# A change to a kernel

A Trainium2 kernel in raw Bass. Each change is traced through the code before it is run; then its result is given, and at the end why.

## The inputs

From the reference program:

~~~python
D_MODEL = 1024
BATCH = 1
SEQ = 256
DEPTH = 2
DEC_BATCH = 8
DEC_SEQ = 1
PAST_LEN = 2048
PAGE_SIZE = 128
N_META = 16
EPS = 1e-6
N_EVEN = (DEPTH + 1) // 2
N_ODD = DEPTH // 2
D_POOL = D_MODEL // 2
POOL_WINDOWS = (2, 4, 8, 16)
N_POOL_GROUPS = len(POOL_WINDOWS)
POOL_GROUP = D_POOL // N_POOL_GROUPS
POOL_BUF = max(POOL_WINDOWS) - 1
D_SSM = D_MODEL - D_POOL
SSM_GROUP = 16
N_SSM_GROUPS = D_SSM // SSM_GROUP
SSM_STATE = 64
D_FF = 2816
GLA_HEADS = 4
GLA_DK = D_MODEL // 2 // GLA_HEADS
GLA_DV = D_MODEL // GLA_HEADS
GLA_KEY = GLA_HEADS * GLA_DK
GLA_VAL = GLA_HEADS * GLA_DV
GLA_GATE_RANK = 16
GLA_GATE_NORM = 16.0
GLA_CHUNK = 64
META_PAD = (-N_META) % GLA_CHUNK
N_EXPERTS = 8
TOP_K = 2
D_EXPERT = 896
kernel_name = "hybrid_pool_s5_gla_moe_step"
~~~

The reference program's inputs, by name, type and shape:

~~~text
x_prompt: float32 [1, 256, 1024]
x_sample: float32 [8, 1, 1024]
state_pool: float32 [1, 8, 15, 512]
state_s5_re: float32 [1, 8, 32, 64]
state_s5_im: float32 [1, 8, 32, 64]
state_gla: float32 [1, 8, 4, 128, 256]
meta_tokens: float32 [16, 1024]
norm_mix_e: float32 [1, 1024]
w_in_e: float32 [1, 1024, 1024]
w_pool: float32 [1, 4, 128, 128]
pool_scale: float32 [1, 512]
s5_a_re: float32 [1, 32, 64]
s5_a_im: float32 [1, 32, 64]
s5_log_dt: float32 [1, 32]
s5_b_re: float32 [1, 32, 64, 16]
s5_b_im: float32 [1, 32, 64, 16]
s5_c_re: float32 [1, 32, 16, 64]
s5_c_im: float32 [1, 32, 16, 64]
s5_d: float32 [1, 512]
w_glu: float32 [1, 512, 512]
b_glu: float32 [1, 512]
w_out_e: float32 [1, 1024, 1024]
norm_ffn_e: float32 [1, 1024]
ffn_w1: float32 [1, 1024, 2816]
ffn_w3: float32 [1, 1024, 2816]
ffn_w2: float32 [1, 2816, 1024]
norm_mix_o: float32 [1, 1024]
w_in_o: float32 [1, 1024, 3072]
w_gk1: float32 [1, 1024, 16]
w_gk2: float32 [1, 16, 512]
b_gk: float32 [1, 512]
gla_norm: float32 [1, 256]
w_out_o: float32 [1, 1024, 1024]
norm_ffn_o: float32 [1, 1024]
w_router: float32 [1, 1024, 8]
moe_w1: float32 [1, 8, 1024, 896]
moe_w3: float32 [1, 8, 1024, 896]
moe_w2: float32 [1, 8, 896, 1024]
norm_final: float32 [1024]
~~~

## The kernel

This version passes the check below. Parts that the changes do not touch are left out, as marked.

~~~python
import math
import concourse.bass as bass
from concourse import mybir
from contextlib import ExitStack
F32 = mybir.dt.float32
U32 = mybir.dt.uint32
ALU = mybir.AluOpType
ACT = mybir.ActivationFunctionType
AX = mybir.AxisListType
P = 128
D = 1024
DC = D // P
NPROMPT = 272
NSAMP = 8
T = NPROMPT + NSAMP
# ... lines 16 to 20 left out
FC = FF // P
H = 4
DV = 256
VC = DV // P
CH = 68
NCH = NPROMPT // CH
SUB = 17
NSUB = CH // SUB
MID = SUB // 2
NE = 8
EC = 896 // P
CAP = 128
EW = EC * P
HW = EW // 2
NRT = 3
RT = -(-T // NRT)
RT0 = [0, RT, T - RT]
# ... lines 38 to 43 stand in the diff
W_IN_E, W_GLU, W_OUT_E = 0, 4, 5
FFN_UP = W_OUT_E + 4
FFN_DOWN = FFN_UP + FC
W_IN_O = FFN_DOWN + FC * DC // UT
W_OUT_O = W_IN_O + 12
MOE = W_OUT_O + 4
DENSE_POOL, DENSE_GLU, DENSE_OUT, DENSE_DOWN, DENSE_IN_O, DENSE_OUT_O, DENSE_MOE = 8, 12, 16, 24, 32, 56, 64
# ... lines 51 to 54 left out
C_ID, C_ONE, C_MASK, C_IOTA = 0, 128, 256, 324
# ... lines 56 to 58 left out
NCST = C_SLOT + 1
# ... lines 60 to 64 left out
def build(nc, xT_d, vecs_d, cst_d, sel_d, s5p_d, h0_d, bblk_d, cblk_d, past_d, wpool_d, main_d,
          up_d, down_d, gk1_d, gk2_d, router_d, sgla_d,
          yT_d, poolp_d, pools_d, s5p_out, s5s_out, glap_d, glas_d):
    ctx = ExitStack()
    with ctx:
        def sb(name, shape, dt=F32):
            return ctx.enter_context(nc.sbuf_tensor(name, shape, dt))
        def sem(name):
            return ctx.enter_context(nc.semaphore(name))
        ring = sb("ring", [P, SLOTS, UNIT])
        xT = sb("xT", [P, DC, T])
        xn = sb("xn", [P, DC, T])
        sq = sb("sq", [P, DC, T])
        rstd = sb("rstd", [P, T])
        vecs = sb("vecs", [P, NVEC])
        cst = sb("cst", [P, NCST])
        ident = cst[:, C_ID:C_ID + P]
        ones = cst[:, C_ONE:C_ONE + P]
        W = 22400
        work = sb("work", [P, W])
        at = [0]
        def region(*shape, rows=P):
            n = int(math.prod(shape))
            v = work[0:rows, at[0]:at[0] + n]
            at[0] += n
            assert at[0] <= W, at[0]
            if len(shape) == 2:
                v = v.rearrange("p (a b) -> p a b", a=shape[0])
            if len(shape) == 3:
                v = v.rearrange("p (a b c) -> p a b c", a=shape[0], b=shape[1])
            return v
        cosT = region(ST, NPROMPT)
        sinT = region(ST, NPROMPT)
        dyn = at[0]
# ... lines 99 to 103 left out
        tab_scratch = [work[:, a:a + 2 * P * n].rearrange("p (x j t) -> p x j t", x=2, t=P)
# ... lines 105 to 112 left out
        pbuf = region(NG, NSAMP * 16).rearrange("p g (b t) -> p g b t", b=NSAMP)
        h0 = region(2, ST, NSAMP)
        buS = region(2, ST, NSAMP)
        hS = region(2, ST, NSAMP)
# ... lines 117 to 120 left out
        nhi = region(ST, NSAMP)
        at[0] = 0
        hF = region(FC, T)
        silF = region(3, T)
        at[0] = 0
        qT = region(H, T)
        kT = region(H, T)
        vT = region(DC, T)
        gS = region(DC, T)
        gx = region(H, T)
        bT = region(H, NPROMPT)
# ... lines 132 to 154 stand in the diff
        at[0] = W - 560 - DC * NE
        assert at[0] >= 0
        router = region(DC, NE)
        oT = xn
        vtok = [sq[0:CH, 0:4, :].rearrange("p a b -> p (a b)")[:, 0:H * DV],
                sq[0:CH, 4:8, :].rearrange("p a b -> p (a b)")[:, 0:H * DV]]
        oG = vT
        at[0] = 0
        xtok = region(NRT, D, rows=RT)
        selT = region(NE, T)
        pick = region(NRT, CAP, rows=RT)
# ... lines 166 to 171 left out
        sel = region(NE, P, rows=NE)
        mT = region(T, rows=NE)
        posT = region(T, rows=NE)
        onesT = region(T, rows=NE)
        top = region(1, rows=1)
# ... lines 177 to 180 left out
        gT = region(T, rows=NE)
        base = region(2, rows=1)
        assert at[0] <= W - 560 - DC * NE, at[0]
        at[0] = W - 560
        rt = region(16, NRT * NE, rows=RT)
        rsc = region(8, NRT, rows=RT)
# ... lines 187 to 193 left out
        banks = [ctx.enter_context(nc.psum_tensor(f"bank{i}", [P, 512], F32)) for i in range(2)]
        pairs = [ctx.enter_context(nc.psum_tensor(f"pair{i}", [P, 2, 512], F32)) for i in range(3)]
        slot_full = [sem(f"slot_full{s}") for s in range(SLOTS)]
        units_used = sem("units_used")
        x_loaded, s5_loaded, late_loaded = sem("x_loaded"), sem("s5_loaded"), sem("late_loaded")
        cst_loaded = sem("cst_loaded")
        l1_loaded = sem("l1_loaded")
        sel_loaded = sem("sel_loaded")
        x_ready = sem("x_ready")
        sq_ready, ss_ready, std_ready, xn_ready = (sem(n) for n in ("sq_ready", "ss_ready", "std_ready", "xn_ready"))
        dve_link, act_link, pool_link = sem("dve_link"), sem("act_link"), sem("pool_link")
        dense_done = sem("dense_done")
        u_copied = sem("u_copied")
        s5_dt, s5_arg, s5_trig, s5_pow = sem("s5_dt"), sem("s5_arg"), sem("s5_trig"), sem("s5_pow")
        bu_done, bu_rot, rot_ready = sem("bu_done"), sem("bu_rot"), sem("rot_ready")
        scan_done, back_done, y_done, y_out = sem("scan_done"), sem("back_done"), sem("y_done"), sem("y_out")
        hs_ready, ys_done = sem("hs_ready"), sem("ys_done")
        d_ready, pool_out = sem("d_ready"), sem("pool_out")
        z_ready, sig_ready, gated = sem("z_ready"), sem("sig_ready"), sem("gated")
        up_done, sil_done = sem("up_done"), sem("sil_done")
        states_out, pool_states = sem("states_out"), sem("pool_states")
        s5_folded, yp_out = sem("s5_folded"), sem("yp_out")
        s5_states = sem("s5_states")
        low_done, low_copied, gk_done, gx_ready, gl_ready, b_ready = (
            sem(n) for n in ("low_done", "low_copied", "gk_done", "gx_ready", "gl_ready", "b_ready"))
        q_copied = sem("q_copied")
        dec_arg, dec_exp, dec_ready = sem("dec_arg"), sem("dec_exp"), sem("dec_ready")
        zero_att = sem("zero_att")
# ... lines 222 to 231 stand in the diff
        logit_done, shifted, exped, taken_ready, mtr_done, pos_ready, ptr_done = (
            sem(n) for n in ("logit_done", "shifted", "exped", "taken_ready", "mtr_done", "pos_ready", "ptr_done"))
        xtr_done, xtr_copied, pbc_done, selT_ready, more_ready = (
            sem(n) for n in ("xtr_done", "xtr_copied", "pbc_done", "selT_ready", "more_ready"))
        up_full = [sem(f"up_full{k}") for k in range(DC)]
        down_full = [sem(f"down_full{f}") for f in range(EC)]
        pick_ready, gate_done, gate_copied, gath_done, xg_copied = (
            sem(n) for n in ("pick_ready", "gate_done", "gate_copied", "gath_done", "xg_copied"))
        up_used, silg_done, hs_ready2, tr_done, hT_copied, down_used, y_copied, sc_done = (
            sem(n) for n in ("up_used", "silg_done", "hs_ready2", "tr_done", "hT_copied", "down_used", "y_copied",
                             "sc_done"))
        fb_tr, fb_gT, fb_gbc, fb_copied, fb_full, fb_up, fb_sil, fb_gpre, fb_gated, fb_down, fb_x = (
            sem(n) for n in ("fb_tr", "fb_gT", "fb_gbc", "fb_copied", "fb_full", "fb_up", "fb_sil", "fb_gpre",
                             "fb_gated", "fb_down", "fb_x"))
        y_saved = sem("y_saved")
        def unit_end(n):
# ... lines 248 to 255 left out
            if n < W_IN_O:
                return dense_done, DENSE_DOWN + -(-UT * (n - FFN_DOWN + 1) // FC)
            if n < W_OUT_O:
                return dense_done, DENSE_IN_O + 2 * (n - W_IN_O + 1)
# ... lines 260 to 262 left out
        def bc(ap, shape):
            return ap.broadcast_to(shape)
# ... lines 265 to 268 left out
        def rotation_tables(eng, link, steps, lo, hi, scratch):
            cT, sT = cosT[:, lo:hi], sinT[:, lo:hi]
            for i in steps:
# ... lines 272 to 275 left out
                pc, ps = (powers[:, i, x, lo:hi].unsqueeze(2).broadcast_to([P, hi - lo, m]) for x in range(2))
# ... lines 277 to 328 left out
        def _(pool):
            links = [0]
            def link(ins):
                links[0] += 1
                ins.then_inc(pool_link, 1)
                pool.wait_ge(pool_link, links[0])
            pool.wait_ge(s5_pow, 1)
            rotation_tables(nc.gpsimd, link, range(DBL0, NDBL), TDVE, ST, tab_scratch[1])
            for j in range(ST):
                pool.wait_ge(scan_done, j + 1)
                if j >= 2:
                    pool.wait_ge(y_done, j - 1)
                g = scanned[:, j % 2]
                nc.gpsimd.tensor_tensor(backC[:, j % 2], g, bc(cosT[:, j:j + 1, :], [P, 2, NPROMPT]), ALU.mult)
                nc.gpsimd.tensor_tensor(backS[:, j % 2], g, bc(sinT[:, j:j + 1, :], [P, 2, NPROMPT]),
                                        ALU.mult).then_inc(back_done, 1)
            pool.wait_ge(s5_states, 1)
# ... lines 346 to 360 stand in the diff
        @block.scalar
        def _(act):
            links = [0]
            def link(ins):
                links[0] += 1
                ins.then_inc(act_link, 1)
                act.wait_ge(act_link, links[0])
            act.dma_start(s5p, s5p_d).then_inc(s5_loaded, 16)
            act.dma_start(xT[:, :, :], xT_d).then_inc(x_loaded, 16)
            act.dma_start(cst[:, :], cst_d).then_inc(cst_loaded, 16)
# ... lines 371 to 380 left out
            def std(i):
                act.wait_ge(ss_ready, i + 1)
                nc.scalar.activation(rstd[:, :], pairs[2][:, 1, 0:T], ACT.Sqrt, scale=1.0 / D,
                                     bias=cst[:, C_EPS:C_EPS + 1]).then_inc(std_ready, 1)
# ... lines 385 to 395 left out
            def copy_u(o):
                act.wait_ge(dense_done, o + 1)
                if o < 4:
                    nc.scalar.copy(ycat[:, 4 + o, :], banks[o % 2][:, 0:T]).then_inc(u_copied, 1)
                else:
                    g = o - 4
                    act.wait_ge(late_loaded, 5 * 16)
                    nc.scalar.copy(upad[:, g, 16:], banks[o % 2][:, 0:NPROMPT])
                    nc.scalar.copy(pbuf[:, g, :, PAST], banks[o % 2][:, NPROMPT:T]).then_inc(u_copied, 1)
# ... lines 405 to 421 left out
            for m in range(4):
# ... lines 423 to 425 left out
                nc.scalar.activation(sig[:, m % 2, :], banks[m % 2][:, 0:T], ACT.Sigmoid,
# ... lines 427 to 432 left out
            act.dma_start(gk2, gk2_d).then_inc(l1_loaded, 16)
# ... lines 434 to 443 left out
            nc.scalar.copy(low, pairs[2][0:16, 0, 0:T]).then_inc(low_copied, 1)
# ... lines 445 to 452 left out
            DB = DENSE_IN_O
            for o in range(16):
                act.wait_ge(dense_done, DB + o + 1)
                b = banks[(DB + o) % 2][:, 0:T]
                if o < 4:
                    nc.scalar.mul(qT[:, o, :], b, float(P) ** -0.5).then_inc(q_copied, 1)
                elif o < 8:
                    nc.scalar.copy(kT[:, o - 4, :], b).then_inc(q_copied, 1)
                else:
                    nc.scalar.copy(vT[:, o - 8, :], b).then_inc(q_copied, 1)
            for n, t in enumerate([qd] + kd):
                act.wait_ge(dec_arg, n + 1)
                nc.scalar.activation(t, t, ACT.Exp).then_inc(dec_exp, 1)
            nc.scalar.activation(qe, bT, ACT.Exp).then_inc(dec_exp, 1)
            act.wait_ge(dec_arg, 6)
            nc.scalar.activation(ke, ke, ACT.Exp).then_inc(dec_exp, 1)
            act.wait_ge(dec_arg, 7)
            nc.scalar.activation(elast, elast, ACT.Exp).then_inc(dec_exp, 1)
            nc.scalar.activation(egS, gx[:, :, NPROMPT:T], ACT.Exp).then_inc(dec_exp, 1)
# ... lines 472 to 508 stand in the diff
                nc.scalar.activation(sq[:, k, :], oT[:, k, :], ACT.Square).then_inc(osq_ready, 1)
            for h in range(H):
                act.wait_ge(oss_done, h + 1)
                nc.scalar.activation(rms[:, h, :], pairs[h % 2][:, 0, 0:T], ACT.Sqrt, scale=1.0 / DV,
                                     bias=cst[:, C_EPS:C_EPS + 1]).then_inc(ostd_ready, 1)
# ... lines 514 to 521 stand in the diff
                act.wait_ge(xtr_done, t + 1)
                for u in range(2):
                    last = nc.scalar.copy(xtok[:, t, u * 512:(u + 1) * 512], pairs[t % 2][0:RT, u, :])
                last.then_inc(xtr_copied, 1)
                if t == 0:
                    act.wait_ge(shifted, 1)
                    nc.scalar.activation(lg, lg, ACT.Exp).then_inc(exped, 1)
            def copy_tokens(e):
                for u in range(2):
                    act.wait_ge(gath_done, 2 * e + (u + 1))
                    nc.scalar.copy(xg[:, 4 * u:4 * u + 4, :],
                                   banks[u][:, :].rearrange("p (a b) -> p a b", a=4)).then_inc(xg_copied, 1)
            def silu_and_transposes(e):
                act.wait_ge(up_used, DC * e + DC)
                nc.scalar.activation(silG, pairs[0][:, :, 0:HW], ACT.Silu).then_inc(silg_done, 1)
                for u in range(2):
                    n = 4 if u == 0 else EC - 4
                    act.wait_ge(tr_done, 2 * e + (u + 1))
                    nc.scalar.copy(hG[:, 4 * u:4 * u + n, :],
                                   banks[u][:, 0:n * CAP].rearrange("p (a b) -> p a b", a=n)).then_inc(hT_copied, 1)
            def copy_output(e):
                act.wait_ge(down_used, EC * e + EC)
                for u in range(2):
                    nc.scalar.copy(yS[:, u * 512:(u + 1) * 512], pairs[2][:, u, :]).then_inc(y_copied, 1)
# ... lines 546 to 557 left out
            with act.If(flag):
                act.wait_ge(fb_tr, 1)
                nc.scalar.copy(gT, banks[1][0:NE, 0:T]).then_inc(fb_gT, 1)
                for e in range(NE):
                    act.wait_ge(fb_gbc, e + 1)
                    nc.scalar.copy(gbc[:, e, :], pairs[1][:, e % 2, 0:T]).then_inc(fb_copied, 1)
                with act.Fori(0, NE) as e:
                    for i in range(EC):
                        act.wait_ge(fb_up, EC * e + (i + 1))
                        nc.scalar.activation(silM, pairs[0][:, 0, 0:T], ACT.Silu).then_inc(fb_sil, 1)
                act.wait_ge(fb_x, 1 + NE * DC)
            for k in range(DC):
                act.wait_ge(x_ready, 8 * (3 + NE) + k + 1 - 8 + 0)
                nc.scalar.activation(sq[:, k, :], xT[:, k, :], ACT.Square).then_inc(sq_ready, 1)
            std(4)
# ... lines 573 to 580 stand in the diff
        def _(dve):
            links = [0]
            def link(ins):
                links[0] += 1
                ins.then_inc(dve_link, 1)
                dve.wait_ge(dve_link, links[0])
            v = nc.vector
            scr = sq[:, :, :].rearrange("p a b -> p (a b)")
            def normalize(i):
                dve.wait_ge(std_ready, i + 1)
                link(v.reciprocal(rstd[:, :], rstd[:, :]))
                for k in range(DC):
                    w = V_NORM[i] + k
                    v.scalar_tensor_tensor(xn[:, k, :], xT[:, k, :], vecs[:, w:w + 1], rstd[:, :],
                                           ALU.mult, ALU.mult).then_inc(xn_ready, 1)
            def residual(first):
                for m in range(DC):
                    dve.wait_ge(dense_done, first + m + 1)
                    v.tensor_tensor(xT[:, m, :], xT[:, m, :], banks[m % 2][:, 0:T], ALU.add).then_inc(x_ready, 1)
# ... lines 600 to 606 left out
            link(v.tensor_scalar(t0, ang, 1.0 / TWO_PI, ROUND, ALU.mult, ALU.add))
            link(v.tensor_scalar(t0, t0, -ROUND, None, ALU.add))
            for part in (PI_1, PI_2, PI_3):
                link(v.scalar_tensor_tensor(ang, t0, -part, ang, ALU.mult, ALU.add))
            link(v.tensor_scalar(ang, ang, math.pi - 1e-6, -math.pi + 1e-6, ALU.min, ALU.max))
            link(v.scalar_tensor_tensor(t1, ang, -1.0, ang, ALU.mult, ALU.max))
            v.tensor_scalar(carg, t1, -1.0, math.pi / 2, ALU.mult, ALU.add).then_inc(s5_arg, 1)
# ... lines 614 to 621 left out
            link(v.tensor_tensor(t1, t1, t2, ALU.add))
            link(v.reciprocal(t1, t1))
            link(v.tensor_scalar(t0, lbr, -1.0, None, ALU.add))
# ... lines 625 to 628 left out
            v.tensor_tensor(fr, fr, t3, ALU.add)
# ... lines 630 to 680 left out
            def skip(c):
# ... lines 682 to 684 left out
                v.scalar_tensor_tensor(z[:, c, 0:NPROMPT], ycat[:, 4 + c, 0:NPROMPT], vecs[:, V_D + c:V_D + c + 1],
                                       pairs[2][:, c % 2, 0:NPROMPT], ALU.mult, ALU.add).then_inc(yp_out, 1)
            def scan(j):
# ... lines 688 to 693 left out
                v.tensor_tensor_scan(g[:, 1], m, rotA[:, j % 2, 1], 0.0, ALU.mult, ALU.add).then_inc(scan_done, 1)
# ... lines 695 to 697 left out
            for j in range(ST):
# ... lines 699 to 701 left out
                src = pairs[j % 2][:, :, 0:NPROMPT]
# ... lines 703 to 705 left out
                v.tensor_tensor(B, src, bc(sinT[:, j:j + 1, :], [P, 2, NPROMPT]), ALU.mult).then_inc(bu_rot, 1)
# ... lines 707 to 721 left out
            shp = [P, ST, NSAMP]
            q = [scr[:, 128 * n:128 * n + 128].rearrange("p (a b) -> p a b", a=ST) for n in range(8)]
            def wide(a):
                return bc(a.unsqueeze(2), shp)
# ... lines 726 to 735 left out
            v.tensor_tensor(q[4], q[4], q[5], ALU.add)
            link(v.tensor_tensor(q[6], q[6], q[7], ALU.add))
            v.tensor_tensor(hS[:, 0], q[0], q[2], ALU.add)
            link(v.tensor_tensor(hS[:, 1], q[4], q[6], ALU.add))
            v.tensor_scalar(nhi, hS[:, 1], -1.0, None, ALU.mult).then_inc(hs_ready, 1)
            cL, sL = cosT[:, :, NPROMPT - 1], sinT[:, :, NPROMPT - 1]
            def times(a, b):
# ... lines 743 to 747 left out
                return v.tensor_tensor(glast[:, 1], t2, t3, ALU.add)
# ... lines 749 to 751 left out
            for c in range(4):
                v.scalar_tensor_tensor(z[:, c, NPROMPT:T], ycat[:, 4 + c, NPROMPT:T], vecs[:, V_D + c:V_D + c + 1],
                                       pairs[0][:, 0, c * NSAMP:(c + 1) * NSAMP], ALU.mult, ALU.add
# ... lines 755 to 758 left out
            residual(DENSE_OUT)
            normalize(1)
            with dve.Fori(0, 2) as r:
                for i in range(SLOTS):
                    dve.wait_ge(sil_done, SLOTS * r + (i + 1))
                    v.tensor_tensor(hF[:, bass.ds(SLOTS * r + i, 1), :].rearrange("p a b -> p (a b)"),
# ... lines 765 to 771 stand in the diff
            for h in range(H):
                last = v.tensor_tensor_scan(bT[:, h, :], cst[:, C_RESET:C_RESET + NPROMPT], gx[:, h, 0:NPROMPT], 0.0,
                                            ALU.mult, ALU.add)
            link(last)
            b_sub = bT.rearrange("p h (n s) -> p (h n) s", s=SUB)
            b_ch = bT.rearrange("p h (n s) -> p (h n) s", s=CH)
            HN = H * NCH
            v.tensor_tensor(qd.rearrange("p h (n s) -> p (h n) s", s=SUB), b_sub,
                            bc(b_sub[:, :, MID:MID + 1], [P, HN * NSUB, SUB]), ALU.subtract).then_inc(dec_arg, 1)
            for i in range(NSUB):
                w = SUB * (i + 1)
                r = SUB * i + MID
                v.tensor_tensor(kd[i].rearrange("p h (n s) -> p (h n) s", s=w), bc(b_ch[:, :, r:r + 1], [P, HN, w]),
                                b_ch[:, :, 0:w], ALU.subtract).then_inc(dec_arg, 1)
# ... lines 786 to 806 stand in the diff
                for i in range(NSUB):
                    w = SUB * (i + 1)
# ... lines 809 to 818 stand in the diff
                    if c == 0:
                        v.tensor_copy(S[:, h, :], kv).then_inc(S_ready, 1)
                    else:
                        if h == 0:
# ... lines 823 to 839 stand in the diff
                for c in range(VC):
                    last = v.scalar_tensor_tensor(oG[:, VC * h + c, :], oT[:, VC * h + c, :],
                                                  vecs[:, V_GNORM + c:V_GNORM + c + 1], rms[:, h, :],
                                                  ALU.mult, ALU.mult)
                link(last)
                dve.wait_ge(q_copied, 24)
                v.tensor_tensor(oG[:, VC * h:VC * h + VC, :], oG[:, VC * h:VC * h + VC, :],
                                gS[:, VC * h:VC * h + VC, :], ALU.mult).then_inc(og_ready, 1)
            residual(DENSE_OUT_O)
            normalize(3)
            shp = [RT, NRT, NE]
# ... lines 851 to 858 stand in the diff
            lp = banks[0][0:RT, 0:NRT * NE].rearrange("p (t e) -> p t e", t=NRT)
            link(v.tensor_reduce(mx, lp, AX.X, ALU.max))
            v.tensor_tensor(lg, lp, bc(mx.unsqueeze(2), shp), ALU.subtract).then_inc(shifted, 1)
            dve.wait_ge(exped, 1)
            link(v.tensor_reduce(sm, lg, AX.X, ALU.add))
            link(v.reciprocal(sm, sm))
            link(v.tensor_tensor(pr, lg, bc(sm.unsqueeze(2), shp), ALU.mult))
# ... lines 866 to 872 left out
            v.tensor_tensor(gates, iota, bc(ix[:, :, 0:1], shp), ALU.is_equal)
            link(v.tensor_tensor(oh2, iota, bc(ix[:, :, 1:2], shp), ALU.is_equal))
            v.tensor_tensor(taken, gates, oh2, ALU.add).then_inc(taken_ready, 1)
            link(v.tensor_tensor(den, mx8[:, :, 0], mx8[:, :, 1], ALU.add))
            link(v.reciprocal(den, den))
            v.tensor_tensor(gates, gates, bc(mx8[:, :, 0:1], shp), ALU.mult)
            link(v.tensor_tensor(oh2, oh2, bc(mx8[:, :, 1:2], shp), ALU.mult))
            link(v.tensor_tensor(gates, gates, oh2, ALU.add))
            link(v.tensor_tensor(gates, gates, bc(den.unsqueeze(2), shp), ALU.mult))
            dve.wait_ge(mtr_done, 1)
            link(v.tensor_copy(mT, banks[1][0:NE, 0:T]))
            link(v.tensor_tensor_scan(posT, onesT, mT, 0.0, ALU.mult, ALU.add))
            link(v.tensor_tensor(mT, mT, posT, ALU.mult))
            v.tensor_scalar(mT, mT, -1.0, None, ALU.add).then_inc(pos_ready, 1)
            dve.wait_ge(ptr_done, 1)
            link(v.tensor_scalar(postok, banks[0][0:RT, 0:NRT * NE].rearrange("p (t e) -> p t e", t=NRT),
                                 1.0, None, ALU.add))
            link(v.tensor_tensor(postok, postok, own, ALU.mult))
            link(v.tensor_scalar(postok, postok, -1.0, None, ALU.add))
            link(v.tensor_reduce(top, banks[0][0:1, 64:64 + NE], AX.X, ALU.max))
# ... lines 893 to 896 left out
            def make_pick(e):
                v.tensor_tensor(pick, bc(cst[0:RT, C_IOTA:C_IOTA + CAP].unsqueeze(1), [RT, NRT, CAP]),
                                bc(postok[:, :, bass.ds(e, 1)], [RT, NRT, CAP]), ALU.is_equal).then_inc(pick_ready, 1)
# ... lines 900 to 907 left out
            def add_output(e):
                for m in range(DC):
                    dve.wait_ge(sc_done, DC * e + (m + 1))
                    v.tensor_tensor(xT[:, m, :], xT[:, m, :], banks[m % 2][:, 0:T], ALU.add).then_inc(x_ready, 1)
# ... lines 912 to 931 left out
            with dve.If(flag):
# ... lines 933 to 935 left out
                with dve.Fori(0, NE) as e:
# ... lines 937 to 942 left out
                    for m in range(DC):
                        dve.wait_ge(fb_down, DC * e + (m + 1))
                        v.tensor_tensor(xT[:, m, :], xT[:, m, :], banks[m % 2][:, 0:T], ALU.add).then_inc(fb_x, 1)
            normalize(4)
        @block.tensor
        def _(pe):
            mm = nc.tensor.matmul
# ... lines 950 to 953 left out
            def bank_free(d):
# ... lines 955 to 964 left out
                elif d < DENSE_OUT_O + 2:
                    pe.wait_ge(q_copied, d - DENSE_IN_O - 1)
                else:
                    pe.wait_ge(x_ready, d - DENSE_OUT_O - 1 + 16)
            def dense(d, unit, tile, kc, rhs, ready=None):
                bank_free(d)
                for k in range(kc):
                    n = unit + (tile + k) // UT
                    if k == 0 or (tile + k) % UT == 0:
                        unit_loaded(n)
                    if ready is not None:
                        pe.wait_ge(ready[0], ready[1] + k + 1)
                    last = mm(banks[d % 2][:, 0:T], slot(n)[:, (tile + k) % UT, :], rhs[:, k, :],
                              start=(k == 0), stop=(k == kc - 1))
                last.then_inc(dense_done, 1)
# ... lines 980 to 991 left out
            def y_tile(j):
# ... lines 993 to 1002 left out
                mm(out, cf[:, 2, j, :], backC[:, j % 2, 1], start=False, stop=True).then_inc(y_done, 1)
            for j in range(ST):
# ... lines 1005 to 1015 left out
                if 8 <= j < 12:
# ... lines 1017 to 1019 left out
                    mm(banks[g % 2][:, 0:T], wpool[:, g, :], ycat[:, g, :], start=True, stop=True
# ... lines 1021 to 1026 left out
            for j in range(ST):
                c, r = j // 4, 32 * (j % 4)
                out = pairs[0][r:r + 32, 0, c * NSAMP:(c + 1) * NSAMP]
                mm(out, cblk[:, 0, j, :], hS[:, 0, j, :], start=True, stop=False)
                last = mm(out, cblk[:, 1, j, :], nhi[:, j, :], start=False, stop=True)
            last.then_inc(ys_done, 1)
            for m in range(4):
                dense(DENSE_GLU + m, W_GLU, 4 * m, 4, z, (z_ready, 0) if m == 0 else None)
            for m in range(DC):
# ... lines 1036 to 1038 left out
                dense(DENSE_OUT + m, W_OUT_E, DC * m, DC, ycat)
            sum_squares(1)
            pe.wait_ge(xn_ready, 2 * DC)
            with pe.Fori(0, 2) as r:
                for i in range(SLOTS):
# ... lines 1044 to 1046 left out
                    for x in range(2):
                        for k in range(DC):
                            last = mm(pairs[i % 3][:, x, 0:T], slot(s)[:, DC * x + k, :], xn[:, k, :],
                                      start=(k == 0), stop=(k == DC - 1))
                    last.then_inc(up_done, 1)
            for m in range(DC):
                dense(DENSE_DOWN + m, FFN_DOWN, FC * m, FC, hF, (gated, GATED0) if m == 0 else None)
            sum_squares(2)
            pe.wait_ge(l1_loaded, 3 * 16)
            for k in range(DC):
                pe.wait_ge(xn_ready, 2 * DC + k + 1)
                last = mm(pairs[2][0:16, 0, 0:T], gk1[:, k, :], xn[:, k, :], start=(k == 0), stop=(k == DC - 1))
            last.then_inc(low_done, 1)
            pe.wait_ge(low_copied, 1)
            for h in range(H):
                if h >= 2:
# ... lines 1063 to 1071 stand in the diff
                        pe.wait_ge(dec_ready, i + 2)
                    if c and i == 0:
                        pe.wait_ge(att_copied, NSUB * c)
                    for h in range(H):
# ... lines 1076 to 1089 stand in the diff
                    pe.wait_ge(dec_ready, 7)
                for h in range(H):
# ... lines 1092 to 1097 stand in the diff
                    pe.wait_ge(o_copied, c)
                    pe.wait_ge(S_ready, H * c)
                for k in range(DC):
                    h = k // VC
                    out = pairs[1][:, k // 4, (k % 4) * CH:(k % 4 + 1) * CH]
                    last = mm(out, vtok[c % 2][:, k * P:(k + 1) * P], attS[:, c % 2, h, :], start=True, stop=(c == 0))
                    if c:
# ... lines 1105 to 1143 stand in the diff
                    pe.wait_ge(ostd_ready, h - 1)
                for c in range(VC):
                    last = mm(pairs[h % 2][:, 0, 0:T], ones, sq[:, VC * h + c, :], start=(c == 0), stop=(c == VC - 1))
                last.then_inc(oss_done, 1)
            pe.wait_ge(og_ready, H)
            for m in range(DC):
                dense(DENSE_OUT_O + m, W_OUT_O, DC * m, DC, oG)
            sum_squares(3)
            pe.wait_ge(xn_ready, 4 * DC)
            for t in range(NRT):
                for k in range(DC):
                    last = mm(banks[0][0:RT, t * NE:(t + 1) * NE], xn[:, k, RT0[t]:RT0[t] + RT], router[:, k, :],
                              start=(k == 0), stop=(k == DC - 1))
            last.then_inc(logit_done, 1)
            for t in range(NRT):
                if t >= 2:
                    pe.wait_ge(xtr_copied, t - 1)
                for k in range(DC):
                    last = nc.tensor.transpose(pairs[t % 2][0:RT, k // 4, (k % 4) * P:(k % 4 + 1) * P],
                                               xn[:, k, RT0[t]:RT0[t] + RT], ident)
                last.then_inc(xtr_done, 1)
            def expert_rows(src):
                for t in (NRT - 1, *range(NRT - 1)):
                    last = nc.tensor.transpose(banks[1][0:NE, RT0[t]:RT0[t] + RT], src[:, t, :],
                                               cst[0:RT, C_ID:C_ID + RT])
# ... lines 1169 to 1172 left out
            for t in range(NRT):
                nc.tensor.transpose(banks[0][0:RT, t * NE:(t + 1) * NE], mT[:, RT0[t]:RT0[t] + RT],
                                    cst[0:NE, C_ID:C_ID + NE])
            nc.tensor.transpose(banks[0][0:1, 64:64 + NE], posT[:, T - 1:T], cst[0:NE, C_ID:C_ID + NE]
                                ).then_inc(ptr_done, 1)
            pe.wait_ge(sel_loaded, 16)
            for e in range(NE):
                if e >= 2:
                    pe.wait_ge(selT_ready, e - 1)
                mm(pairs[2][:, e % 2, 0:T], sel[:, e, :], mT, start=True, stop=True).then_inc(pbc_done, 1)
            def gather(e):
                pe.wait_ge(pick_ready, e + 1)
                for t in range(NRT):
                    last = mm(pairs[2][:, 0, 0:1], pick[:, t, :], gates[:, t, bass.ds(e, 1)],
                              start=(t == 0), stop=(t == NRT - 1))
                last.then_inc(gate_done, 1)
                for k in range(DC):
                    for t in range(NRT):
                        last = mm(banks[k // 4][:, (k % 4) * CAP:(k % 4 + 1) * CAP], xtok[:, t, k * P:(k + 1) * P],
# ... lines 1192 to 1255 left out
            with pe.If(flag):
# ... lines 1257 to 1259 left out
                for e in range(NE):
                    if e >= 2:
                        pe.wait_ge(fb_copied, e - 1)
                    mm(pairs[1][:, e % 2, 0:T], sel[:, e, :], gT, start=True, stop=True).then_inc(fb_gbc, 1)
# ... lines 1264 to 1282 left out
def kernel(**inputs):
# ... lines 1284 to 1303 left out
    cst = np.zeros((P, NCST), f)
# ... lines 1305 to 1372 left out
~~~

## The check

Each version is built for the chip and then run in the instruction-level simulator with its race detector on. The run must end, and the outputs must be finite and agree with the reference within bounds. A version can fail by a data race, a semaphore race, a deadlock, NaN or inf, wrong values, a read of memory that it has not written, or a refusal by the build. The simulator fills memory that was never written with NaN and refuses most reads of bytes that still belong to an earlier tile.

## Change 1, to the kernel above

~~~diff
--- before.py
+++ after.py
@@ -38,6 +38,7 @@
 TDVE = 10
 NDBL = math.ceil(math.log2(NPROMPT))
 DBL0 = 4
+NBUF = 3
 UT = 16
 UNIT = UT * P
 SLOTS = 11
@@ -132,23 +133,21 @@
         mark = at[0]
         qd = region(H, NPROMPT)
         kd = [region(H, NCH * SUB * (i + 1)) for i in range(NSUB)]
-        samp1 = work[:, mark:mark + 2 * H * DV].rearrange("p (a b c) -> p a b c", a=2, b=H)
         gl = work[:, mark:mark + H * T].rearrange("p (a b) -> p a b", a=H)
         qe = region(H, NPROMPT)
         ke = region(H, NPROMPT)
         elast = region(H, NCH)
+        vblk = work[0:NSAMP, at[0]:at[0] + 2 * H * DV].rearrange("p (n v) -> p n v", n=2)
         attS = region(2, H, CH, rows=CH)
         ketok = region(H * P, rows=CH)
         S = region(H, DV)
-        samp0 = region(2, H, DV)
-        samp = [samp0, samp1]
-        vblk_at = at[0]
-        vblk = region(2, 2 * DV, rows=NSAMP)
+        samp = region(NBUF, H, DV)
+        ktok_at = at[0]
         ktokS = region(H * P, rows=NSAMP)
         vtokS = region(H * DV, rows=NSAMP)
         egS = region(H, NSAMP)
         gk1 = region(DC, 16)
-        gk2 = work[0:16, vblk_at:vblk_at + H * P]
+        gk2 = work[0:16, ktok_at:ktok_at + H * P]
         low = work[0:16, mark:mark + T]
         rms = gx
         assert at[0] <= W - 560 - DC * NE, at[0]
@@ -222,10 +221,9 @@
         vtr_done, vtr_copied, ktr_done, ktr_copied = (sem(n) for n in ("vtr_done", "vtr_copied", "ktr_done", "ktr_copied"))
         att_done, att_copied, o_done, o_copied, kv_done, S_ready = (
             sem(n) for n in ("att_done", "att_copied", "o_done", "o_copied", "kv_done", "S_ready"))
-        str_done, str_copied, samp_loaded0, samp_loaded1 = (
-            sem(n) for n in ("str_done", "str_copied", "samp_loaded0", "samp_loaded1"))
-        samp_loaded = [samp_loaded0, samp_loaded1]
-        samp_saved = [sem("samp_saved0"), sem("samp_saved1")]
+        str_done, str_copied = sem("str_done"), sem("str_copied")
+        samp_loaded = [sem(f"samp_loaded{n}") for n in range(NBUF)]
+        samp_saved = [sem(f"samp_saved{n}") for n in range(NBUF)]
         vblk_ready, outer_done, samp_ready, so_done, so_copied = (
             sem(n) for n in ("vblk_ready", "outer_done", "samp_ready", "so_done", "so_copied"))
         osq_ready, oss_done, ostd_ready, og_ready = (sem(n) for n in ("osq_ready", "oss_done", "ostd_ready", "og_ready"))
@@ -346,15 +344,27 @@
             pool.dma_start(s5p_out, glast).then_inc(states_out, 16)
             pool.wait_ge(hs_ready, 1)
             pool.dma_start(s5s_out, hS).then_inc(states_out, 16)
+            def load_sample(b):
+                pool.dma_start(samp[:, b % NBUF], sgla_d[:, b]).then_inc(samp_loaded[b % NBUF], 16)
+            def save_sample(b):
+                pool.wait_ge(samp_ready, b + 1)
+                pool.dma_start(glas_d[:, b], samp[:, b % NBUF]).then_inc(samp_saved[b % NBUF], 16)
+            pool.wait_ge(xn_ready, 3 * DC)
+            for b in range(NBUF):
+                load_sample(b)
             pool.wait_ge(str_copied, 3)
-            for n in range(NSAMP // 2 * H):
-                b, h = 2 * (n // H), n % H
-                if n >= 2:
-                    pool.wait_ge(outer_done, n - 1)
-                nc.gpsimd.tensor_tensor(vblk[:, n % 2].rearrange("p (b v) -> p b v", b=2),
-                                        bc(vtokS[:, h * DV:(h + 1) * DV].unsqueeze(1), [NSAMP, 2, DV]),
-                                        bc(cst[0:NSAMP, C_ID + b:C_ID + b + 2].unsqueeze(2), [NSAMP, 2, DV]),
+            for b in range(NSAMP):
+                if b >= 2:
+                    pool.wait_ge(outer_done, b - 1)
+                nc.gpsimd.tensor_tensor(vblk[:, b % 2], vtokS, bc(cst[0:NSAMP, C_ID + b:C_ID + b + 1], [NSAMP, H * DV]),
                                         ALU.mult).then_inc(vblk_ready, 1)
+                if b:
+                    save_sample(b - 1)
+                if b >= 2 and b - 2 + NBUF < NSAMP:
+                    pool.wait_ge(so_done, b - 1)
+                    pool.wait_ge(samp_saved[(b - 2) % NBUF], 16 * ((b - 2) // NBUF + 1))
+                    load_sample(b - 2 + NBUF)
+            save_sample(NSAMP - 1)
             pool.wait_ge(S_ready, H * NCH)
             pool.dma_start(glap_d, S).then_inc(states_out, 16)
             pool.wait_ge(states_out, 3 * 16)
@@ -472,37 +482,30 @@
             for o in range(16, 24):
                 act.wait_ge(dense_done, DB + o + 1)
                 nc.scalar.activation(gS[:, o - 16, :], banks[(DB + o) % 2][:, 0:T], ACT.Silu).then_inc(q_copied, 1)
-            act.dma_start(samp[0], sgla_d[:, 0:2]).then_inc(samp_loaded[0], 16)
-            for c in range(NCH):
+                if o == 16:
+                    act.wait_ge(str_done, 3)
+                    nc.scalar.copy(ktokS, pairs[0][0:NSAMP, 0, :]).then_inc(str_copied, 1)
+                    nc.scalar.copy(vtokS[:, 0:512], pairs[0][0:NSAMP, 1, :]).then_inc(str_copied, 1)
+                    nc.scalar.copy(vtokS[:, 512:1024], pairs[1][0:NSAMP, 0, :]).then_inc(str_copied, 1)
+            act.wait_ge(so_done, NSAMP)
+            nc.scalar.copy(oT[:, :, NPROMPT:T],
+                           pairs[2][:, 1, 0:DC * NSAMP].rearrange("p (b a) -> p a b", a=DC)).then_inc(so_copied, 1)
+            def values_as_rows(c):
                 act.wait_ge(vtr_done, c + 1)
                 if c >= 2:
                     act.wait_ge(kv_done, 2 * (c - 1))
                 for u in range(2):
                     last = nc.scalar.copy(vtok[c % 2][:, u * 512:(u + 1) * 512], pairs[0][0:CH, u, :])
                 last.then_inc(vtr_copied, 1)
+            values_as_rows(0)
+            for c in range(NCH):
                 act.wait_ge(o_done, c + 1)
                 for u in range(2):
                     last = nc.scalar.copy(oT[:, 4 * u:4 * u + 4, c * CH:(c + 1) * CH],
                                           pairs[1][:, u, 0:4 * CH].rearrange("p (a b) -> p a b", a=4))
                 last.then_inc(o_copied, 1)
-            act.wait_ge(str_done, 3)
-            nc.scalar.copy(ktokS, pairs[0][0:NSAMP, 0, :]).then_inc(str_copied, 1)
-            nc.scalar.copy(vtokS[:, 0:512], pairs[0][0:NSAMP, 1, :]).then_inc(str_copied, 1)
-            nc.scalar.copy(vtokS[:, 512:1024], pairs[1][0:NSAMP, 0, :]).then_inc(str_copied, 1)
-            def load_pair(p):
-                act.dma_start(samp[p % 2], sgla_d[:, 2 * p:2 * p + 2]).then_inc(samp_loaded[p % 2], 16)
-            act.wait_ge(att_done, NSUB * NCH)
-            load_pair(1)
-            for p in range(NSAMP // 2):
-                act.wait_ge(samp_ready, H * (p + 1))
-                act.dma_start(glas_d[:, 2 * p:2 * p + 2], samp[p % 2]).then_inc(samp_saved[p % 2], 16)
-                if p + 2 < NSAMP // 2:
-                    act.wait_ge(so_done, p + 1)
-                    act.wait_ge(samp_saved[p % 2], 16)
-                    load_pair(p + 2)
-            act.wait_ge(so_done, NSAMP // 2)
-            nc.scalar.copy(oT[:, :, NPROMPT:T],
-                           pairs[1][:, 1, 0:DC * NSAMP].rearrange("p (b a) -> p a b", a=DC)).then_inc(so_copied, 1)
+                if c + 1 < NCH:
+                    values_as_rows(c + 1)
             act.wait_ge(so_copied, 1)
             act.wait_ge(o_copied, NCH)
             for k in range(DC):
@@ -514,8 +517,8 @@
             for k in range(DC):
                 squares(3, k)
             std(3)
-            for b in (0, 1):
-                act.wait_ge(samp_saved[b], 16 * NSAMP // 4)
+            for b in range(NBUF):
+                act.wait_ge(samp_saved[b], 16 * len(range(b, NSAMP, NBUF)))
             act.wait_ge(states_out, 3 * 16)
             act.dma_start(sel, sel_d).then_inc(sel_loaded, 16)
             for t in range(NRT):
@@ -573,8 +576,6 @@
             for k in range(DC):
                 act.wait_ge(xn_ready, 8 * 4 + k + 1)
                 act.dma_start(yT_d[:, k, :], xn[:, k, :]).then_inc(y_saved, 16)
-            for s in (0, 1):
-                act.wait_ge(samp_saved[s], 16 * NSAMP // 4)
             act.wait_ge(pool_states, 2 * 16)
             act.wait_ge(y_saved, 16 * DC)
         @block.vector
@@ -765,7 +766,6 @@
                                     silF[:, i % 3, :], pairs[i % 3][:, 1, 0:T], ALU.mult).then_inc(gated, 1)
             residual(DENSE_DOWN)
             normalize(2)
-            v.memset(attS, 0.0)
             dve.wait_ge(gl_ready, 1)
             link(v.scalar_tensor_tensor(gx, gx, 0.0, gl, ALU.min, ALU.subtract))
             link(v.tensor_scalar(gx, gx, 1.0 / 16.0, None, ALU.mult))
@@ -786,21 +786,34 @@
             v.tensor_tensor(ke.rearrange("p h (n s) -> p (h n) s", s=CH), bc(b_ch[:, :, CH - 1:CH], [P, HN, CH]),
                             b_ch, ALU.subtract).then_inc(dec_arg, 1)
             v.tensor_copy(elast.rearrange("p h n -> p (h n)").unsqueeze(2), b_ch[:, :, CH - 1:CH]).then_inc(dec_arg, 1)
+            def decayed(n):
+                dve.wait_ge(dec_exp, n + 1)
+                if n == 0:
+                    v.tensor_tensor(qd, qd, qT[:, :, 0:NPROMPT], ALU.mult).then_inc(dec_ready, 1)
+                elif n <= NSUB:
+                    w = SUB * n
+                    k3 = kd[n - 1].rearrange("p h (n s) -> p h n s", s=w)
+                    v.tensor_tensor(k3, k3, k4[:, :, :, 0:w], ALU.mult).then_inc(dec_ready, 1)
+                elif n == NSUB + 1:
+                    v.tensor_tensor(qe, qe, qT[:, :, 0:NPROMPT], ALU.mult).then_inc(dec_ready, 1)
+                else:
+                    v.tensor_tensor(ke, ke, kT[:, :, 0:NPROMPT], ALU.mult).then_inc(dec_ready, 1)
             k4 = kT[:, :, 0:NPROMPT].rearrange("p h (n s) -> p h n s", s=CH)
             dve.wait_ge(q_copied, 8)
-            dve.wait_ge(dec_exp, 1)
-            v.tensor_tensor(qd, qd, qT[:, :, 0:NPROMPT], ALU.mult).then_inc(dec_ready, 1)
-            for i in range(NSUB):
-                w = SUB * (i + 1)
-                dve.wait_ge(dec_exp, i + 2)
-                k3 = kd[i].rearrange("p h (n s) -> p h n s", s=w)
-                v.tensor_tensor(k3, k3, k4[:, :, :, 0:w], ALU.mult).then_inc(dec_ready, 1)
-            dve.wait_ge(dec_exp, 6)
-            v.tensor_tensor(qe, qe, qT[:, :, 0:NPROMPT], ALU.mult).then_inc(dec_ready, 1)
-            dve.wait_ge(dec_exp, 7)
-            v.tensor_tensor(ke, ke, kT[:, :, 0:NPROMPT], ALU.mult).then_inc(dec_ready, 1)
-            dve.wait_ge(dec_exp, 8)
-            for c in range(NCH):
+            for b in range(NSAMP):
+                if b < NSUB + 3:
+                    decayed(b)
+                if b == 0:
+                    dve.wait_ge(dec_exp, NSUB + 5)
+                dve.wait_ge(samp_loaded[b % NBUF], 16 * (b // NBUF + 1))
+                dve.wait_ge(outer_done, b + 1)
+                for h in range(H):
+                    last = v.scalar_tensor_tensor(samp[:, b % NBUF, h, :], samp[:, b % NBUF, h, :], egS[:, h, b:b + 1],
+                                                  pairs[b % 2][:, h // 2, (h % 2) * DV:(h % 2 + 1) * DV],
+                                                  ALU.mult, ALU.add)
+                last.then_inc(samp_ready, 1)
+            link(v.memset(attS, 0.0))
+            def mask_scores(c):
                 if c >= 2:
                     dve.wait_ge(o_done, c - 1)
                 dve.wait_ge(att_done, NSUB * (c + 1))
@@ -809,10 +822,16 @@
                     a = pairs[2][0:w, 1, 0:H * CH].rearrange("p (h t) -> p h t", h=H)[:, :, SUB * i:w]
                     m = bc(cst[0:w, C_MASK + SUB * i:C_MASK + w].unsqueeze(1), [w, H, SUB])
                     v.tensor_tensor(attS[0:w, c % 2, :, SUB * i:w], a, m, ALU.mult).then_inc(att_copied, 1)
+            def keys_as_rows(c):
                 dve.wait_ge(ktr_done, c + 1)
                 if c:
                     dve.wait_ge(kv_done, 2 * c)
                 v.tensor_copy(ketok, pairs[2][0:CH, 0, :]).then_inc(ktr_copied, 1)
+            mask_scores(0)
+            keys_as_rows(0)
+            for c in range(NCH):
+                if c + 1 < NCH:
+                    mask_scores(c + 1)
                 for h in range(H):
                     dve.wait_ge(kv_done, 2 * c + h // 2 + 1)
                     kv = banks[h // 2][:, (h % 2) * DV:(h % 2 + 1) * DV]
@@ -823,17 +842,8 @@
                             dve.wait_ge(S_ready, H * c)
                         v.scalar_tensor_tensor(S[:, h, :], S[:, h, :], elast[:, h, c:c + 1], kv,
                                                ALU.mult, ALU.add).then_inc(S_ready, 1)
-            dve.wait_ge(dec_exp, 9)
-            for n in range(NSAMP // 2 * H):
-                p, h = n // H, n % H
-                if h == 0:
-                    dve.wait_ge(samp_loaded[p % 2], 16 * (p // 2 + 1))
-                dve.wait_ge(outer_done, n + 1)
-                for s in range(2):
-                    b = 2 * p + s
-                    last = v.scalar_tensor_tensor(samp[p % 2][:, s, h, :], samp[p % 2][:, s, h, :], egS[:, h, b:b + 1],
-                                                  banks[n % 2][:, s * DV:(s + 1) * DV], ALU.mult, ALU.add)
-                last.then_inc(samp_ready, 1)
+                if c + 1 < NCH:
+                    keys_as_rows(c + 1)
             for h in range(H):
                 dve.wait_ge(ostd_ready, h + 1)
                 link(v.reciprocal(rms[:, h, :], rms[:, h, :]))
@@ -851,8 +861,8 @@
             mx, sm, den = (rsc[:, n] for n in range(3))
             iota = bc(cst[0:RT, C_IOTA:C_IOTA + NE].unsqueeze(1), shp)
             own = bc(cst[0:RT, C_OWN:C_OWN + NRT].unsqueeze(2), shp)
-            for b in (0, 1):
-                dve.wait_ge(samp_saved[b], 16 * NSAMP // 4)
+            for b in range(NBUF):
+                dve.wait_ge(samp_saved[b], 16 * len(range(b, NSAMP, NBUF)))
             dve.wait_ge(states_out, 3 * 16)
             v.memset(onesT, 1.0)
             dve.wait_ge(logit_done, 1)
@@ -1063,9 +1073,36 @@
                     pe.wait_ge(gx_ready, h - 1)
                 mm(pairs[h % 2][:, 0, 0:T], gk2[:, h * P:(h + 1) * P], low, start=True, stop=True
                    ).then_inc(gk_done, 1)
-            for o in range(24):
+            for o in range(17):
                 dense(DENSE_IN_O + o, W_IN_O, DC * o, DC, xn)
-            for c in range(NCH):
+            pe.wait_ge(q_copied, 16)
+            for part in range(3):
+                for k in range(4):
+                    src = kT[:, k, NPROMPT:T] if part == 0 else vT[:, 4 * (part - 1) + k, NPROMPT:T]
+                    dst = (pairs[0][0:NSAMP, 0], pairs[0][0:NSAMP, 1], pairs[1][0:NSAMP, 0])[part]
+                    last = nc.tensor.transpose(dst[:, k * P:(k + 1) * P], src, ident)
+                last.then_inc(str_done, 1)
+            def sample_output(b):
+                pe.wait_ge(samp_ready, b + 1)
+                for k in range(DC):
+                    last = mm(pairs[2][:, 1, b * DC + k:b * DC + k + 1],
+                              samp[:, b % NBUF, k // VC, (k % VC) * P:(k % VC + 1) * P],
+                              qT[:, k // VC, NPROMPT + b:NPROMPT + b + 1], start=True, stop=True)
+                last.then_inc(so_done, 1)
+            for b in range(NSAMP):
+                if 17 + b < 24:
+                    dense(DENSE_IN_O + 17 + b, W_IN_O, DC * (17 + b), DC, xn)
+                pe.wait_ge(vblk_ready, b + 1)
+                if b >= 2:
+                    pe.wait_ge(samp_ready, b - 1)
+                for h in range(H):
+                    last = mm(pairs[b % 2][:, h // 2, (h % 2) * DV:(h % 2 + 1) * DV], ktokS[:, h * P:(h + 1) * P],
+                              vblk[:, b % 2, h * DV:(h + 1) * DV], start=True, stop=True)
+                last.then_inc(outer_done, 1)
+                if b:
+                    sample_output(b - 1)
+            sample_output(NSAMP - 1)
+            def scores(c):
                 for i in range(NSUB):
                     w = SUB * (i + 1)
                     if c == 0:
@@ -1076,14 +1113,14 @@
                         last = mm(pairs[2][0:w, 1, h * CH + SUB * i:h * CH + w], kd[i][:, h, c * w:(c + 1) * w],
                                   qd[:, h, c * CH + SUB * i:c * CH + w], start=True, stop=True)
                     last.then_inc(att_done, 1)
+            def value_rows(c):
                 if c:
                     pe.wait_ge(vtr_copied, c)
-                else:
-                    pe.wait_ge(q_copied, 16)
                 for k in range(DC):
                     last = nc.tensor.transpose(pairs[0][0:CH, k // 4, (k % 4) * P:(k % 4 + 1) * P],
                                                vT[:, k, c * CH:(c + 1) * CH], ident)
                 last.then_inc(vtr_done, 1)
+            def key_rows(c):
                 if c:
                     pe.wait_ge(ktr_copied, c)
                 else:
@@ -1092,6 +1129,7 @@
                     last = nc.tensor.transpose(pairs[2][0:CH, 0, h * P:(h + 1) * P],
                                                ke[:, h, c * CH:(c + 1) * CH], ident)
                 last.then_inc(ktr_done, 1)
+            def chunk_output(c):
                 pe.wait_ge(att_copied, NSUB * (c + 1))
                 pe.wait_ge(vtr_copied, c + 1)
                 if c:
@@ -1105,39 +1143,26 @@
                         last = mm(out, S[:, h, (k % VC) * P:(k % VC + 1) * P], qe[:, h, c * CH:(c + 1) * CH],
                                   start=False, stop=True)
                 last.then_inc(o_done, 1)
+            def state_update(c):
                 pe.wait_ge(ktr_copied, c + 1)
-                if c == 0:
-                    pe.wait_ge(q_copied, 24)
                 for h in range(H):
                     last = mm(banks[h // 2][:, (h % 2) * DV:(h % 2 + 1) * DV], ketok[:, h * P:(h + 1) * P],
                               vtok[c % 2][:, h * DV:(h + 1) * DV], start=True, stop=True)
                     if h % 2:
                         last.then_inc(kv_done, 1)
-            pe.wait_ge(vtr_copied, NCH)
-            pe.wait_ge(o_copied, NCH)
-            for part in range(3):
-                for k in range(4):
-                    src = kT[:, k, NPROMPT:T] if part == 0 else vT[:, 4 * (part - 1) + k, NPROMPT:T]
-                    dst = (pairs[0][0:NSAMP, 0], pairs[0][0:NSAMP, 1], pairs[1][0:NSAMP, 0])[part]
-                    last = nc.tensor.transpose(dst[:, k * P:(k + 1) * P], src, ident)
-                last.then_inc(str_done, 1)
-            pe.wait_ge(S_ready, H * NCH)
-            for n in range(NSAMP // 2 * H):
-                p, h = n // H, n % H
-                pe.wait_ge(vblk_ready, n + 1)
-                if n >= 2:
-                    pe.wait_ge(samp_ready, n - 1)
-                mm(banks[n % 2][:, :], ktokS[:, h * P:(h + 1) * P], vblk[:, n % 2, :], start=True, stop=True
-                   ).then_inc(outer_done, 1)
-                if h == H - 1:
-                    pe.wait_ge(samp_ready, n + 1)
-                    for s in range(2):
-                        b = 2 * p + s
-                        for k in range(DC):
-                            last = mm(pairs[1][:, 1, b * DC + k:b * DC + k + 1],
-                                      samp[p % 2][:, s, k // VC, (k % VC) * P:(k % VC + 1) * P],
-                                      qT[:, k // VC, NPROMPT + b:NPROMPT + b + 1], start=True, stop=True)
-                    last.then_inc(so_done, 1)
+            key_rows(0)
+            value_rows(0)
+            pe.wait_ge(so_copied, 1)
+            scores(0)
+            pe.wait_ge(q_copied, 24)
+            for c in range(NCH):
+                chunk_output(c)
+                if c + 1 < NCH:
+                    scores(c + 1)
+                    value_rows(c + 1)
+                state_update(c)
+                if c + 1 < NCH:
+                    key_rows(c + 1)
             for h in range(H):
                 pe.wait_ge(osq_ready, VC * (h + 1))
                 if h >= 2:
~~~

### Trace

1. The diff, hunk by hunk:
   - NBUF = 3 is added.
   - Regions: `vblk` becomes [8, 2, 1024] laid over the start of attS/ketok/S, `samp` becomes three slots, and gk2 moves to `ktok_at`.
   - Semaphores: `samp_loaded` and `samp_saved` become three each.
   - Pool: now loads, saves and builds `vblk` once per sample.
   - Activation: str copies move to o == 16, `so_copied` comes before the chunks, `values_as_rows` is split out, and the sample DMAs and their waits go.
   - Act, sel DMA: waits on three `samp_saved`. The closing waits on `samp_saved` go.
   - Vector: the early memset of attS goes, a sample loop with `decayed` precedes the chunks, and mask/keys are skewed. Later waits use NBUF.
   - PE: 17 dense tiles, sample transposes, a sample loop with the other 7 tiles, then a skewed chunk loop.

2. Space, in columns. mark = 1120+1120+2240+2240+1120+1088 = 8928. qd ends at 10016, kd at 12736, qe at 13824, ke at 14912, elast at 14928. `vblk` covers 14928..16976. attS ends at 15472, ketok at 15984, S at 17008, samp at 20080, ktokS at 20592, vtokS at 21616, egS at 21648, gk1 at 21776. The limit is 22400-560-64 = 21776, so the assert holds with equality.

3. Does `vblk` collide with attS, ketok or S? DVE writes them only after its sample loop, whose last trip waits `outer_done` 8. By then PE has read every `vblk`, and each Pool write precedes its `vblk_ready`. `link(v.memset(attS, 0.0))` then orders the memset before the masks. Closed.

4. gk2 at 20080..20592: PE reads it in the gk matmuls, and Activation overwrites it as ktokS after `str_done` 3, later in PE order. Layer 0's use of those columns and the waits before the gk2 DMA are partly left out. The first samp loads wait `xn_ready` 24; whether that covers the earlier states_out DMAs also rests on omitted lines.

5. Slots of samp. Pool loads 0, 1, 2. At b=2 it saves sample 1, waits `so_done` 1 and samp_saved[0] 16, and loads 3. At b=5 it waits `so_done` 4 and samp_saved[0] ≥ 16*(3//3+1) = 32, and loads 6. At b=6 it waits samp_saved[1] 32 (samples 1 and 4) and loads 7. DVE waits samp_loaded[0] 48 for b=6. No two DMAs on one semaphore are in flight together. Final counts of 48, 48 and 32 match 3, 3 and 2 saves.

6. Can the sample loop deadlock? PE stops at 17 tiles and waits `q_copied` 16, which Activation gives after o=15. Activation's Exps need `dec_arg`, which DVE gives before its sample loop. At o=16 it needs `dense_done` for that tile, then `str_done` 3. Pool gets `str_copied` 3 and issues `vblk_ready` 1. PE b=2 waits `samp_ready` 1. Pool b=2 waits `outer_done` 1 and `so_done` 1, the latter from PE's trip b=1. Tile 23 comes at b=6. Every wait points backward.

7. PSUM in that loop. Outer products alternate pairs[0] and pairs[1], and trip b waits `samp_ready` b-1, so DVE has finished b-2. The transposes in those pairs are copied before `vblk_ready` 1. Outputs go to pairs[2][:,1] columns b*8.., and scores(0) waits `so_copied` 1 before that bank is reused. oT is xn: Activation writes its sample columns after `so_done` 8, which follows tile 23. Closed.

8. Operands: ktokS [8,128] against vblk [8,256] gives [128,256], one 256-column half of a bank. GpSimd touches only SBUF there. `decayed` n=0..6 waits `dec_exp` 1..7, and b=0 waits 9, which covers elast and egS.

9. Chunk loop. PE runs output(0), scores(1), value_rows(1), state_update(0), key_rows(1). DVE runs mask(1), S from kv(0), keys(1). Output(1) wants `att_copied` 8, `vtr_copied` 2, `o_copied` 1 and `S_ready` 4, all reachable. At c=1, mask(2) waits `o_done` 1 and `att_done` 12, and scores(2) follows output(1). state_update(1) wants `ktr_copied` 2, given before mask(2). At c=3, output wants `S_ready` 12, then state_update(3) wants `ktr_copied` 4. No cycle. S writes at c follow `kv_done` of c, hence output(c).

10. vtok lives in sq: `vtok = [sq[0:CH, 0:4, :]..., sq[0:CH, 4:8, :]...]`. `values_as_rows(c)` waits `kv_done` 2*(c-1) for c >= 2: 2 at c=2, 4 at c=3. That frees each half from its previous reader.

11. Who frees vtok for the next owner of sq? PE's last readers are chunk_output(3) and then state_update(3), whose rhs is `vtok[c % 2]` = vtok[1] = sq[0:68, 4:8]. The latter's completion is `kv_done` 7 and 8. Activation after the loop has only:
   `act.wait_ge(so_copied, 1)`, `act.wait_ge(o_copied, NCH)`, then `nc.scalar.activation(sq[:, k, :], oT[:, k, :], ACT.Square)`.
   `so_copied` is its own early copy. `o_copied` 4 follows `o_done` 4, raised by chunk_output(3) before state_update(3) starts.

12. Is there another edge? The last `kv_done` wait on Activation is 4. In the old order Activation waited `so_done` 4 here, and PE reached that only after `S_ready` 16, hence after `kv_done` 8. Moving samples first turned `so_done` into an early event, so that cover is gone. DVE's `S_ready` 16 does not reach Activation before the squares. So Square for k=4..7 writes sq[0:68, 4:8] while PE may still read it as vtok[1]. PE and ScalarE are separate instruction streams; the Trainium skill's architecture page says they meet only through semaphores. Nothing orders this pair.

13. vtok[0] escapes: its last reader state_update(2) precedes chunk_output(3) in PE order, so `o_done` 4 covers it.

14. Weighing: space, slot counts, PSUM reuse and progress hold, while gk2's move rests on omitted lines. The unordered pair is present on every schedule, whatever the timing. After `o_done` 4 PE has only four matmuls left to issue, so the values may well survive, but a detector that looks for ordering should report Activation's write to sq against PE's read of vtok[1]. The forecast is a data race at the end of the chunk loop.

Verdict before the run: it fails with a data race (chance of passing: 6 in 100).

### Result

The version failed with a data race.

~~~text
RaceCondition: Single-core race (core 0)
WRITE(sq) without proper synchronization with prior op READ(sq) which is PE instruction #1321, but this WRITE is only synchronized with PE instructions through #1320.
Prior Instruction I-3893 :  PE Matmult wait:S[ktr_copied]>=4 out=[dt.float32@bank0_set:[[512, 128], [1, 256]]] in=[dt.float32@sq_set+1120:[[2240, 68], [1, 256]], dt.float32@work_set+15472:[[22400, 68], [1, 128]]] start_tensor_calc=True stop_tensor_calc=True tile_size=(128, 128) tile_position=(0, 0) 
Current Instruction I-963 : ACT Activation out=[dt.float32@sq_set+1120:[[2240, 128], [1, 280]]] in=[dt.float32@xn_set+1120:[[2240, 128], [1, 280]], 0, 1, 0] func=ActivationFunctionType.Square  update:S[osq_ready]++1
~~~

## Trying a fix

Steps 11 and 12 found this fault: PE #1321, waiting `ktr_copied` 4, is state_update(3) at h=0 reading `vtok[1]` (sq+1120); the write is Square at k=4. Activation must wait for both final `kv_done` increments before its squares.

~~~diff
--- before.py
+++ after.py
@@ -509,4 +509,5 @@
             act.wait_ge(so_copied, 1)
             act.wait_ge(o_copied, NCH)
+            act.wait_ge(kv_done, 2 * NCH)
             for k in range(DC):
                 nc.scalar.activation(sq[:, k, :], oT[:, k, :], ACT.Square).then_inc(osq_ready, 1)
~~~

`kv_done` rises twice per chunk, so 2 * NCH = 8 follows the last matmul that reads `vtok[1]`, and every square comes after it. state_update(3) needs `ktr_copied` 4 and `vtr_copied` 4, given before any square, so the wait adds no cycle. No space or increment changes. The remaining risk is a later fault that this message hid, among the reused work columns and omitted lines; the printed waits on `samp_saved` and `states_out` make that unlikely. Chance of passing: 88 in 100.

The patched version passed the check.

The run confirms that ordering Activation's squares behind the last state update removes the race and brings no deadlock or wrong output; the patched version was not run on a chip. It cures the fault. Squares for k=0..3, which touch only `vtok[0]`, now wait as well, so the wait gives up their possible overlap with that update. A wait placed just before k=4 would keep it. Nothing else of the change is lost.

## Why change 1 failed

The rule, from the message and the Trainium skill's architecture page: where two engines touch the same bytes and at least one of them writes, the later access needs a semaphore path from the earlier access's completion.

Before the change, Activation waited `str_done` 3 and `so_done` 4 after the chunks. PE raised both after its last state update, so they covered the read of `vtok[1]`.

The hazard is real on a chip too: an early Square would put squares into the values feeding the last state `S`. Whether the timing lets it happen was not run.

The trace in hindsight. The trace's forecast was right, and steps 11 and 12 decided it. Step 13's finding that `vtok[0]` escapes fits the reported offset. Step 12 credits the old cover to `so_done` 4 alone; `str_done` 3, waited on earlier by Activation, also followed the last state update. Step 2's ketok start of 15472 appears in the message as `work_set+15472`. Step 4 left gk2's move and the first samp loads on omitted lines; the patched version keeps both and passes, which settles them for the simulator only. The run showed no second fault.

To carry over. When work is moved ahead of a loop, list every wait that stood after the loop on each engine and ask which buffer's last reads or writes it covered. Here an aliased buffer (`vtok` over `sq`) had its final matmul reads covered only by the moved samples' semaphores.
